# A change to a kernel

A Trainium2 kernel in raw Bass. Each change is traced through the code before it is run; then its result is given, and at the end why.

## The inputs

From the reference program:

~~~python
D_MODEL = 1024
BATCH = 1
SEQ = 256
DEPTH = 2
CHUNK = 64
Q_BLOCK = 128
LN_EPS = 1e-5
DEEPNORM_ALPHA = (2 * DEPTH) ** 0.25
DEEPNORM_BETA = (8 * DEPTH) ** -0.25
D_FF = 2816
FFN_RES = 0.5
H_A = 8
HD_A = 64
ROT_A = HD_A // 4
ROPE_THETA = 500000.0
A_W = H_A * 2 * HD_A
H_B = 16
P_B = 64
D_INNER = H_B * P_B
G_B = 2
N_B = 128
CONV_B = 4
CONV_DIM = D_INNER + 2 * G_B * N_B
H_C = 16
HD_C = 64
C_W = H_C * HD_C
N_BRANCH = 3
BR_W = 1024
_SEGMENTS = (A_W, A_W, A_W, D_INNER, CONV_DIM, H_B, C_W, C_W, C_W, N_BRANCH * D_MODEL)
SPLIT_POINTS = tuple(int(v) for v in np.cumsum(_SEGMENTS)[:-1])
N_IN = int(sum(_SEGMENTS))
DEPTH_2 = 1
D_MIX = D_MODEL
HEAD_DIM = 64
GDN_HEADS = (D_MIX // 2) // HEAD_DIM
GDN_WIDTH = GDN_HEADS * HEAD_DIM
CONV_K = 4
SWA_Q_HEADS = (D_MIX // 2) // HEAD_DIM
SWA_KV_HEADS = 2
SWA_GROUP = SWA_Q_HEADS // SWA_KV_HEADS
SWA_Q_WIDTH = SWA_Q_HEADS * HEAD_DIM
SWA_KV_WIDTH = SWA_KV_HEADS * HEAD_DIM
WINDOW = 128
BLOCK = 128
N_GROUPS = 4
def setup_inputs(seed=0):
    out = dict(first_inputs(seed))
    for name, value in second_inputs(seed + 1).items():
        if name != "x":
            out[name + "_2"] = value
    return out
def setup_inputs(seed=0):
    import zlib
    import numpy as np
    out = dict(_drawn_inputs(seed))
    spreads = {}
    factors = {'gate_bias': 8.0,
     'diff_lambda': 3.077,
     'diff_subln_g': 8.0,
     'ssm_conv_b': 7.289,
     'ssm_D': 8.0,
     'ssm_norm_g': 8.0,
     'b_ada_2': 4.749,
     'gdn_out_norm_2': 3.968,
     'q_norm_2': 8.0,
     'k_norm_2': 8.0,
     'sinks_2': 64.0,
     'b_group_2': 24.557,
     'b_router_2': 27.769}
    for name, (base, spread) in spreads.items():
        noise = np.random.default_rng([zlib.crc32(name.encode()), seed]).standard_normal(out[name].shape)
        drawn = base * np.exp(spread * noise) if base else spread * noise
        out[name] = jnp.asarray(drawn.astype(out[name].dtype))
    for name, factor in factors.items():
        out[name] = (out[name] * factor).astype(out[name].dtype)
    return out
~~~

## The kernel

This version passes the check below. Parts that the changes do not touch are left out, as marked.

~~~python
from contextlib import ExitStack
import numpy as np
import concourse.bass as bass
from concourse import mybir
F32 = mybir.dt.float32
F32R = mybir.dt.float32r
I32 = mybir.dt.int32
ACT = mybir.ActivationFunctionType
ALU = mybir.AluOpType
AX = mybir.AxisListType
P = 128
TT = 2
TOK = P * TT
D = 1024
KT = D // P
# ... lines 16 to 22 left out
RMS_EPS = 1e-6
# ... lines 24 to 35 left out
EXPERTS, GROUPS, PER_GROUP = 32, 4, 8
ROUTE = GROUPS + EXPERTS
W2 = dict(qkv=0, z=3 * G2W, ab=4 * G2W, sq=4 * G2W + 2 * H2, skv=5 * G2W + 2 * H2)
LEVELS = 6
TILES = TT + GROUPS - 1
SLOTS = TILES * P
ADA_COLS = 6 * D // (2 * LAYERS)
NS, NH = 12, 6
CHUNK_COLS = 1024
R_XBC, R_GATES, R_QKC, R_MT, R_BRT, ROOM = 2048, 5192, 6984, 7240, 13128, 17224
R_SPARE = ROOM - D
R_PERM, R_SLOTS, R_WSLOT, R_H, R_ROUTE, R_PERM_T, R_PLAN = 6144, 7424, 8064, 8192, 10240, 10624, 11904
# ... lines 48 to 63 left out
    half, c = P // 2, np.arange(P // 2)[None, :]
# ... lines 65 to 67 left out
    half = ROT_A // 2
# ... lines 69 to 83 left out
    at, cols = 0, []
# ... lines 85 to 91 left out
N_CONSTS = CONSTS["slots"][0]
def build(nc, A, out, stop=99):
# ... lines 94 to 100 left out
    def sem(name):
        return ctx.enter_context(nc.semaphore(name))
    consts = sb("consts", [P, -(-N_CONSTS // 8) * 8])
# ... lines 104 to 108 left out
    merged = sb("merged", [P, TT, D])
    hidden = sb("hidden", [P, TT * D])
    small = sb("small", [P, 256])
    gate_row = sb("gate_row", [P, D])
    vecs = sb("vecs", [P, 1536])
    room = sb("room", [P, ROOM])
    ps = ctx.enter_context(nc.psum_tensor("ps", [P, 8, 512], F32))
    def const(name, rows=P):
        at, n = CONSTS[name]
        return consts[0:rows, at:at + n]
    ident = const("ident")
    def view(t, at, *dims):
        n = int(np.prod(dims))
        names = " ".join(f"d{i}" for i in range(len(dims)))
        return t[:, at:at + n].rearrange(f"p ({names}) -> p {names}", **{f"d{i}": d for i, d in enumerate(dims)})
# ... lines 124 to 128 left out
    tok_hi, tok_lo = over("tok_hi", [P, TT, D], "hidden"), over("tok_lo", [P, TT, D], "merged")
    perm = over("perm", [P, TT, SLOTS], "room", R_PERM)
# ... lines 131 to 140 left out
    def bc(ap, shape):
        return ap.to_broadcast(shape) if not isinstance(shape, int) else ap.to_broadcast([shape])
    def view_bank(b, *dims):
        names = " ".join(f"d{i}" for i in range(len(dims)))
        n = int(np.prod(dims))
        return ps[:, b, 0:n].rearrange(f"p ({names}) -> p {names}", **{f"d{i}": d for i, d in enumerate(dims)})
    full = [sem(f"full{s}") for s in range(NS)]
    rounded, split, used = sem("rounded"), sem("split"), sem("used")
    evac_act, evac_dve = sem("evac_act"), sem("evac_dve")
    pow_asked, pow_done = sem("pow_asked"), sem("pow_done")
    feat_turned, feat_rounded, feat_split = sem("to_features"), sem("feat_rounded"), sem("feat_split")
# ... lines 152 to 154 left out
        chunks = halves = evac_act = evac_dve = turns = powers = sums = 0
        pair = 1
        released = {0: (), 1: ()}
    plan = Counted()
    stream = []
    class Chunk:
        def __init__(self, pieces, cols=CHUNK_COLS):
# ... lines 162 to 189 left out
    def tick_dve(dve, c, i=None):
        if c.n + NH < len(stream):
            split_chunk(dve, stream[c.n + NH], i)
# ... lines 193 to 226 left out
        def __init__(self, src, dst):
            self.src, self.dst = src, dst
            self.number = plan.turns
            plan.turns += 1
        def value(self, kp):
            return 4 * self.number + kp + 1
# ... lines 233 to 241 left out
        def act(self, act, kp, bank):
            act.wait_ge(feat_turned, self.value(kp))
            nc.scalar.copy(self.dst[0][:, 2 * kp:2 * kp + 2, :], view_bank(bank, 2, TOK)).then_inc(feat_rounded, 1)
        def dve(self, dve, kp, bank):
            dve.wait_ge(feat_rounded, self.value(kp))
            k = slice(2 * kp, 2 * kp + 2)
            nc.vector.tensor_tensor(self.dst[1][:, k, :], view_bank(bank, 2, TOK), self.dst[0][:, k, :], ALU.subtract).then_inc(feat_split, 1)
    class TileTurn:
        def __init__(self):
            self.number = plan.turns
            plan.turns += 1
        def value(self, n):
            return 4 * self.number + n + 1
# ... lines 255 to 257 left out
        def bank(self, t, half):
            return 2 * t + half
        def parts(self, t, half):
            return [part[:, 4 * half:4 * half + 4, t * P:(t + 1) * P] for part in xT]
        def pe(self, pe, t, half):
            for kk in range(4):
                k = 4 * half + kk
                ins = pe.transpose(ps[:, self.bank(t, half), kk * P:(kk + 1) * P], x[:, t, k * P:(k + 1) * P], ident)
            ins.then_inc(feat_turned, 1)
        def act(self, act, t, half):
            act.wait_ge(feat_turned, self.value(2 * t + half))
            nc.scalar.copy(self.parts(t, half)[0], view_bank(self.bank(t, half), 4, P)).then_inc(feat_rounded, 1)
        def dve(self, dve, t, half):
            dve.wait_ge(feat_rounded, self.value(2 * t + half))
            hi_part, lo_part = self.parts(t, half)
            nc.vector.tensor_tensor(lo_part, view_bank(self.bank(t, half), 4, P), hi_part, ALU.subtract).then_inc(feat_split, 1)
    class TurnPair:
        def __init__(self, turn, half):
            self.turn, self.half = turn, half
            self.pair = plan.pair
            self.released = plan.released[self.pair]
            plan.released[self.pair] = ((feat_split, turn.value(2 * half + 1)),)
# ... lines 280 to 285 left out
        def act(self, act):
            for j in range(2):
                self.turn.act(act, 2 * self.half + j, 4 + 2 * self.pair + j)
        def dve(self, dve):
            for j in range(2):
                self.turn.dve(dve, 2 * self.half + j, 4 + 2 * self.pair + j)
    class Dense:
        def __init__(self, kind, w, col, n, stat, dst=None, gate=None, banks=None, evacs=(1, 1)):
# ... lines 294 to 317 left out
        def pe(self, pe, c, half, tiles=(0, 1)):
# ... lines 319 to 401 left out
    class Gated:
        LAST = 0
        def __init__(self, units, gate_up, down_rows, weight=None, gate=None, free=None, peeled=0, gap=None):
# ... lines 405 to 420 left out
        def gate_pieces(self, u, c):
            def pieces(slot, i):
                t = view(raw[slot], 0, 2, 2 * UF)
                gate, up = self.gate_up(u if i is None else i * 2 + u, 2 * c)
# ... lines 425 to 431 left out
        def await_sum(self, eng, t):
            if t == 0:
                eng.wait_ge(acc_ready, self.sum)
            else:
                eng.wait_ge(used, self.done)
        def halves(self, u, t, i):
            return (0 if i is None else i * 4) + (self.n + 2 * u + t + 1)
        def bank(self, u, t):
            return (6 if u == 0 else 4) + t
# ... lines 441 to 446 left out
        def pairs_of_units(self, eng, unit, last=None):
# ... lines 448 to 502 left out
        def pe(self, pe, before, norm):
            def gate_up(u, i, which=range(4)):
                for c in which:
                    self.chunk_products(pe, u, i, c, (0, 1))
# ... lines 507 to 604 left out
        def gated(self, dve, u, t, i):
            dve.wait_ge(sil_done, self.halves(u, t, i))
            if u:
                dve.wait_ge(hid_turned, self.halves(u - 1, t, i))
            nc.vector.tensor_tensor(hid[:, t, :], sil[:, t, :], ps[:, self.bank(u, t), UF:2 * UF], ALU.mult).then_inc(hid_done, 1)
# ... lines 610 to 678 left out
    cols2 = vecs[:, 1360:1432]
    mod_flat = vecs[:, 1300:1348]
    mod = view(vecs, 1300, 6, KT)
    scales = view(vecs, 1432, 2, KT)
    class ModulationPieces:
# ... lines 684 to 687 left out
        acc = room[:, KT * ADA_COLS:(KT + 1) * ADA_COLS]
        gaps = 0
        TILES = ADA_COLS // P
# ... lines 691 to 703 left out
    class Gap:
        BANK = 5
        def __init__(self):
            self.first = pieces.gaps
            pieces.gaps += 1
            self.number = pieces.gaps
            plan.released[0] = ((pieces.copied, self.number),)
# ... lines 711 to 733 left out
                ins = pe.matmul(ps[:, self.BANK, tile:tile + 1], pieces.acc[:, tile * P:(tile + 1) * P], const("ones")[:, 0:1], start=True, stop=True)
            if part:
                ins.then_inc(pieces.summed, 1)
        def dve(self, dve):
            dve.wait_ge(pieces.summed, self.number)
            n = pieces.TILES
            nc.vector.tensor_copy(mod_flat[:, self.first * n:(self.first + 1) * n], ps[:, self.BANK, 0:n]).then_inc(pieces.copied, 1)
    norm_par = sem("norm_par")
    ln_added, ln_squared, ln_done = (sem(f"ln_{n}") for n in ("added", "squared", "done"))
    class Norm:
        def __init__(self, l, nth, source, r, g, b, before, gap, turned=True):
# ... lines 745 to 758 left out
        def add(self, dve, t):
            self.source.await_sum(dve, t)
            acc = ps[:, 2 * t:2 * t + 2, :].rearrange("p a b -> p (a b)")
# ... lines 762 to 782 left out
        def power(self, pool, t):
            pool.wait_ge(pow_asked, self.power_of(t))
            nc.gpsimd.tensor_tensor(small[:, 32 + t:33 + t], small[:, 30 + t:31 + t], const("minus_half")[:, 0:1], ALU.pow).then_inc(pow_done, 1)
        def turn(self, pe, t, half):
# ... lines 787 to 794 left out
        def square(self, act, t):
# ... lines 796 to 806 left out
    class Merge:
        def __init__(self, l, nth, r):
            self.l, self.nth, self.r = l, nth, r
            self.wb = A["w_branch"][l:l + 1, r].rearrange("z k n -> (z k) n")
            self.gates = merged if nth == 0 else view(room, R_GATES, TT, D)
            self.gate, self.branch = [], []
# ... lines 813 to 820 left out
        def added(self, half):
# ... lines 822 to 847 left out
    class DiffAttention:
# ... lines 849 to 851 left out
        w_turned, wT_done, out_done, squared, ready = (sem(f"a_{n}") for n in ("w_turned", "wT", "out", "squared", "ready"))
        BANK_Q, BANK_K, BANK_S = 0, 1, 2
        qkv = view(room, 0, 3, TT, D)
# ... lines 855 to 867 left out
        def __init__(self, l):
            self.l = l
            plan.powers += 1
            self.power = plan.powers
# ... lines 872 to 876 left out
        def pool(self, pool):
            pool.wait_ge(pow_asked, self.power)
            nc.gpsimd.tensor_tensor(self.st[:, 32:48], self.st[:, 16:32], const("minus_half")[:, 0:16], ALU.pow).then_inc(pow_done, 1)
# ... lines 880 to 1008 left out
    class StickBreaking:
# ... lines 1010 to 1015 left out
        lg = [view(room, R_GATES + 768 * j, 3, 2, P) for j in range(2)]
# ... lines 1017 to 1019 left out
        def __init__(self, l):
            self.l = l
# ... lines 1022 to 1033 left out
        def sums(self, pe, j):
# ... lines 1035 to 1038 left out
            ones, from_ = self.sum_ones[:, 0:P], self.sum_ones[:, P:2 * P]
# ... lines 1040 to 1108 left out
    class Convolve:
        first, added, done = sem("conv_first"), sem("conv_added"), sem("conv_done")
        count = 0
        def __init__(self, src, dst, taps, bias):
            self.src, self.dst, self.taps, self.bias = src, dst, taps, bias
            self.n = Convolve.count
            Convolve.count += CONV_GROUPS
# ... lines 1116 to 1141 left out
    class Scan:
# ... lines 1143 to 1146 left out
        spread, seg = sem("b_spread"), sem("b_seg")
# ... lines 1148 to 1167 left out
        def __init__(self, l):
            self.l = l
            plan.powers += 1
            self.power = plan.powers
            self.convolve = Convolve(xbc, self.conv, self.cw, True)
# ... lines 1173 to 1189 left out
        def pool(self, pool):
            pool.wait_ge(pow_asked, self.power)
            nc.gpsimd.tensor_tensor(self.st[:, 8:12], self.st[:, 4:8], const("minus_half")[:, 0:4], ALU.pow).then_inc(pow_done, 1)
# ... lines 1193 to 1227 left out
        def bank(self, q):
            return 2 - 2 * (q % 2)
# ... lines 1230 to 1310 left out
                V.tensor_tensor(o3[:, 0:3:2, :], c3[:, 0:3:2, :], bc(const("upto").unsqueeze(1), [P, 2, P]), ALU.mult)
# ... lines 1312 to 1323 left out
        def dve_weights(self, dve, q):
            dve.wait_ge(self.exped, self.nth(q))
            c_b = self.cbm[:, q // 2, :].rearrange("p (b n) -> p b n", b=3)
            nc.vector.tensor_tensor(self.e[q % 2], self.e[q % 2], bc(c_b.unsqueeze(2), [P, 3, 4, P]), ALU.mult).then_inc(self.weighed, 1)
# ... lines 1328 to 1353 left out
    class OutProduct:
        def __init__(self, l, w):
# ... lines 1356 to 1369 left out
        def await_sum(self, eng, t):
            if t == 0:
                eng.wait_ge(acc_ready, self.sum)
            else:
                eng.wait_ge(used, self.done)
        def pe(self, pe, which, tiles=(0, 1)):
# ... lines 1376 to 1388 left out
    class Mixer:
        STICK = 5
        def __init__(self, l, turn_x):
# ... lines 1392 to 1396 left out
            qkv, qk_c, v_c = DiffAttention.qkv, StickBreaking.qk, StickBreaking.v
# ... lines 1398 to 1836 left out
    def ffn(l, w_in, w_out, gate, before, gap):
        v_in = layer_of(A[w_in], l).rearrange("(k p) n -> p k n", p=P)
        v_out = layer_of(A[w_out], l)
        def gate_up(u, k):
            v = v_in[:, k:k + 2, :]
            return v[:, :, bass.ds(u * UF, UF)], v[:, :, bass.ds(u * UF + FF, UF)]
        def down_rows(u, c):
            return v_out[bass.ds(u * UF + c * P, P), :]
        return Gated(UNITS, gate_up, down_rows, gate=gate, free=(pieces.copied, before.number) if before else (pieces.turned, 2) if gap.first == 0 else None, gap=gap)
    turn_x = ToFeatures(x, xT)
    class Layer:
        def __init__(self, l, before, gap):
# ... lines 1849 to 1873 left out
        def act(self, act):
            self.ffn1.act(act, self.norm1)
            self.mixer.act(act, self.norm2)
            self.ffn2.act(act, self.norm3)
# ... lines 1878 to 1913 left out
    layers = []
# ... lines 1915 to 1921 left out
    def power(nth):
        return powers_before + nth + 1
# ... lines 1924 to 1926 left out
    router_w = view(vecs, 352, KT, ROUTE)
    router_b = vecs[:, 640:676]
# ... lines 1929 to 1934 left out
    gates2 = ln_par
# ... lines 1936 to 1941 left out
        for t in range(TT):
            pool.dma_start(pos_i[:, t:t + 1], A["positions_2"][:, t * P:(t + 1) * P].rearrange("b p -> p b")).then_inc(cols_par, 16)
# ... lines 1944 to 1950 stand in the diff
                    ins = pe.matmul(ps[:, 2 * g + k // 4, (k % 4) * P:(k % 4 + 1) * P], mod[:, 2 + 3 * g, k:k + 1].to_broadcast([P, P]), ident,
                                    start=True, stop=True)
            ins.then_inc(self.spread, 1)
        def act(self, act):
            act.wait_ge(self.spread, self.SPREAD)
            nc.scalar.copy(gates2.rearrange("p a b -> p (a b)"), ps[:, 0:4, :].rearrange("p a b -> p (a b)")).then_inc(self.spread, 1)
        def dve(self, dve):
            V = nc.vector
            dve.drain()
# ... lines 1960 to 1970 stand in the diff
            self.number = plan.turns
            plan.turns += 1
        def value(self, kp):
            return 4 * self.number + kp + 1
# ... lines 1975 to 1988 stand in the diff
        def power_at(self, t):
            return power(self.power) if t else layers[-1].norm3.power_of(0) + 1
        def power_tile(self, pool, t):
            pool.wait_ge(pow_asked, self.power_at(t))
            nc.gpsimd.tensor_tensor(small[:, 4 + t:5 + t], small[:, 2 + t:3 + t], const("minus_half")[:, 0:1], ALU.pow).then_inc(pow_done, 1)
        def norm_tile(self, dve, t):
            dve.wait_ge(pow_done, self.power_at(t))
            for q in range(4):
                c = slice(q * D // 4, (q + 1) * D // 4)
                nc.vector.tensor_scalar(merged[:, t, c], x[:, t, c], small[:, 4 + t:5 + t], None, ALU.mult).then_inc(self.normed, 1)
        def square(self, act, t):
# ... lines 2000 to 2002 left out
            nc.scalar.activation(self.h.rearrange("p k n -> p (k n)")[:, t * D:(t + 1) * D], x[:, t, :], ACT.Square, accum_out=small[:, t:t + 1]).then_inc(self.squared, 1)
        def split_features(self, dve):
            V = nc.vector
            for kp in range(4):
                k = slice(2 * kp, 2 * kp + 2)
                dve.wait_ge(feat_rounded, self.value(kp))
                V.tensor_copy(xT[0][:, k, :], self.h[:, k, :])
# ... lines 2010 to 2073 stand in the diff
    kv_s = view(room, 5200, TT, 2 * KV2 * HD2)
    w_2 = A["w_in_2"].rearrange("z k n -> (z k) n")
    mod_mix = Modulate(0, 0)
    class DeltaRule:
# ... lines 2078 to 2081 left out
        CW, TOKEN0, SQUARED, AB_LOG, BETA, EXPS, GATE, OUT_SQUARED = 1, 2, 3, 4, 5, 6, 7, 8
# ... lines 2083 to 2137 left out
            nc.gpsimd.tensor_tensor(self.rs_, self.ss, const("minus_half")[:, 0:32], ALU.pow).then_inc(pow_done, 1)
# ... lines 2139 to 2163 left out
                nc.gpsimd.tensor_tensor(self.rs_[:, c], self.ss[:, c], const("minus_half")[:, 0:H2], ALU.pow).then_inc(pow_done, 1)
# ... lines 2165 to 2531 left out
    class Project:
        def __init__(self):
# ... lines 2534 to 2549 left out
        def tick_dve(self, dve, b, *chunks):
            for c in chunks:
                if b.chunks[c].n + NH < self.last:
                    tick_dve(dve, b.chunks[c])
        def pe(self, pe):
# ... lines 2555 to 2560 stand in the diff
            self.chunks_pe(pe, self.sq, range(2))
            delta.pe_tokens(pe, 0)
# ... lines 2563 to 2577 left out
        def act(self, act):
            qkv = self.qkv
# ... lines 2580 to 2604 left out
            delta.act_exps(act)
            modulation.act(act)
            self.z.evacuate_act(act)
# ... lines 2608 to 2614 stand in the diff
                conv.dve(dve, g, 1)
                self.tick_dve(dve, qkv[g + 1], 1)
                conv.dve(dve, g, 2)
# ... lines 2618 to 2637 left out
    class TurnBranches(ToFeatures):
        ORDER = (2, 3, 0, 1)
        def value(self, kp):
            return 4 * self.number + self.ORDER.index(kp) + 1
    class WindowAttention:
        squared, normed, scaled, roped, gated = (sem(f"s_{n}") for n in ("squared", "normed", "scaled", "roped", "gated"))
# ... lines 2644 to 2648 left out
        half = HD2 // 2
# ... lines 2650 to 2654 left out
        junk = view(xT_lo_work, 0, TT * (H2 + KV2), HD2)
# ... lines 2656 to 2659 left out
        ang, turns = (view(sil[:, i, :], 0, 2, TT, HD2 // 2) for i in range(2))
        turn = TurnBranches(br, brT)
# ... lines 2662 to 2765 left out
            nc.gpsimd.tensor_tensor(self.rs_, self.ss, const("minus_half")[:, 0:20], ALU.pow).then_inc(self.normed, 1)
# ... lines 2767 to 2830 left out
        def dve_peaks(self, dve, g, tiles=(0, 1)):
# ... lines 2832 to 2850 left out
        def dve_out(self, dve, g):
# ... lines 2852 to 2854 left out
            for t in range(TT):
                ins = nc.vector.tensor_tensor(br[:, t, G2W + 256 * g:G2W + 256 * (g + 1)].rearrange("p (h d) -> p h d", d=HD2), o[:, t],
                                              bc(self.inv[g][:, t, :].unsqueeze(2), [P, self.GQ, HD2]), ALU.mult)
# ... lines 2858 to 2865 stand in the diff
        hot = view(room, R_ROUTE + 100, TT, GROUPS)
        cnt = view(room, R_ROUTE + 120, TT, PER_GROUP)
        prod = view(room, R_ROUTE + 160, TT, GROUPS, PER_GROUP)
        ing, hot1, hot2, tmp = (view(room, R_ROUTE + 256 + 16 * i, TT, PER_GROUP) for i in range(4))
# ... lines 2870 to 2876 left out
        weights = view(room, R_WSLOT, TILES, PER_GROUP)
        def __init__(self, turn):
            self.turn = turn
            self.gathers = plan.turns
            plan.turns += 3
        def gathered(self, n):
            return 4 * self.gathers + n
        def load(self, pool):
            at, n = CONSTS["slots"]
# ... lines 2886 to 2906 stand in the diff
                for n, (t, src) in enumerate(parts):
                    ins = pe.matmul(ps[:, k // 2, k % 2 * TOK:(k % 2 + 1) * TOK], src[:, t, k * P:(k + 1) * P], perm[:, t, 0:TOK], start=(n == 0), stop=(n == 3))
                if k % 2:
                    ins.then_inc(feat_turned, 1)
            pe.wait_ge(self.chosen, self.SLOTTED_ALL)
            for k in range(KT):
                if 2 <= k < 6:
                    pe.wait_ge(feat_rounded, self.gathered(k - 1))
                elif k >= 6:
                    pe.wait_ge(feat_rounded, self.gathered(4 + k - 5))
# ... lines 2917 to 2930 stand in the diff
                    ins = pe.transpose(ps[:, 2 + i % 4 // 2, i % 2 * TOK + t * P:i % 2 * TOK + (t + 1) * P], perm[:, t, i * P:(i + 1) * P].bitcast(F32), ident)
            ins.then_inc(slots_turned, 1)
# ... lines 2933 to 2940 left out
        def act(self, act):
            act.wait_ge(self.chosen, self.MAXED)
            nc.scalar.activation(self.sub, self.sub, ACT.Exp).then_inc(self.softened, 1)
        def act_soft(self, act):
            act.wait_ge(self.chosen, self.DIFFED)
# ... lines 2946 to 2948 left out
        def act_first(self, act):
            for k in range(KT):
                act.wait_ge(feat_turned, self.gathered(k // 2 + 1))
                ins = self.affine(Modulate.h[:, k, :], ps[:, k // 2, k % 2 * TOK:(k % 2 + 1) * TOK], k)
                if k % 2:
                    ins.then_inc(feat_rounded, 1)
        def act_rest(self, act, ks):
            for k in ks:
                act.wait_ge(feat_turned, self.gathered(4 + k + 1))
                self.affine(rank_h[:, :, k, :], view_bank(self.bank(k), GROUPS - 1, P), k).then_inc(feat_rounded, 1)
        def first_of(self, dve, hot, values, top, n):
# ... lines 2960 to 2962 left out
            for t in range(TT):
                V.tensor_tensor_scan(self.cnt[:, t, 0:n], const("ones")[:, 0:n], hot[:, t, :], 0.0, ALU.mult, ALU.add)
            dve.drain()
# ... lines 2966 to 2973 stand in the diff
            dve.drain()
            V.tensor_tensor(self.sub, gl, bc(self.gm.unsqueeze(2), [P, TT, GROUPS]), ALU.subtract).then_inc(self.chosen, 1)
            self.first_of(dve, self.hot, gl, self.gm, GROUPS).then_inc(self.chosen, 1)
# ... lines 2977 to 2985 left out
            dve.wait_ge(self.counted, self.COUNTED)
# ... lines 2987 to 3038 left out
        def dve_combine(self, dve):
            V = nc.vector
            dve.wait_ge(self.softened, 1)
            V.tensor_reduce(self.gs, self.sub, AX.X, ALU.add)
            dve.wait_ge(self.softened, 2)
# ... lines 3044 to 3050 left out
            dve.drain()
            V.tensor_tensor(self.hot1, self.hot1, bc(self.w1.unsqueeze(2), [P, TT, PER_GROUP]), ALU.mult)
# ... lines 3053 to 3061 stand in the diff
            plan.sums += 1
            self.sum, self.turn = plan.sums, turn
            w = A["w_out_2"].rearrange("z k n -> (z k) n")
# ... lines 3065 to 3075 stand in the diff
                w = ch.parts(2, 512)
                if tiles[0] == 0:
                    pe.wait_ge(split, ch.n + 1)
                    pe.wait_ge(feat_split, self.turn.value(c))
# ... lines 3080 to 3083 left out
                if tiles[-1] == 1:
                    ins.then_inc(used, 1)
            return ins
        def pe(self, pe):
            window.pe_branches(pe, (2, 3))
# ... lines 3089 to 3095 stand in the diff
                round_chunk(act, ch)
        def round_below(self, act):
# ... lines 3098 to 3102 left out
        def act(self, act):
            for ch in self.chunks[0:2]:
                tick_act(act, ch)
        def dve(self, dve):
            tick_dve_next(dve, self.chunks[0])
            tick_dve(dve, self.chunks[1])
    slots_turned, slotsT_done = sem("slots_turned"), sem("slotsT_done")
    y_gated, y_rounded, y_split, returned, x_done = (sem(n) for n in ("y_gated", "y_rounded", "y_split", "returned", "x_done"))
    class Experts:
        TURN_SLOTS, TURN_LAST, RETURN = 10, 12, 27
        REST = 2
        def __init__(self, router):
# ... lines 3115 to 3128 left out
        def gate_pieces(self, u, c):
            def pieces(slot, i):
                t = view(raw[slot], 0, 2, 2 * UF)
                gate, up = (self.expert(n, u)[:, 2 * c:2 * c + 2, :] for n in ("w_gate_2", "w_up_2"))
# ... lines 3133 to 3145 left out
        def bank(self, u, j):
            return (6 if u == 0 else 4) + self.place(u, j)
# ... lines 3148 to 3165 left out
        def gate_up(self, pe, u, which=range(4)):
# ... lines 3167 to 3211 left out
        def down_last(self, pe):
            u = EXPERTS - 1
            pe.wait_ge(hidT_done, self.half(u, 0))
            for half in range(2):
                for c, ch in enumerate(self.Dn[u]):
# ... lines 3217 to 3219 left out
                    if half == 1:
                        ins.then_inc(used, 1)
# ... lines 3222 to 3225 left out
        def bring_back(self, pe, t, half, tiles):
            for i in tiles:
                for part in (y_hi[i], y_lo[i]):
                    ins = pe.matmul(ps[:, self.sum_bank(t, half), :], permT[:, i, t * P:(t + 1) * P], part[:, half * 512:(half + 1) * 512],
                                    start=(i == 0 and part is y_hi[0]), stop=(i == TILES - 1 and part is y_lo[i]), skip_group_check=True)
            return ins
# ... lines 3232 to 3242 stand in the diff
                self.gate_up(pe, u)
                self.down(pe, u - 1)
# ... lines 3245 to 3262 left out
        def act(self, act):
            router = self.router
# ... lines 3265 to 3300 left out
        def dve(self, dve):
            V, router = nc.vector, self.router
# ... lines 3303 to 3305 left out
            def gate_sums(u):
                dve.wait_ge(used, self.Dn[u][-1].used)
                for tile in self.tiles(u):
                    b = self.sums(tile)
                    V.tensor_tensor(y_sum[tile][:], ps[:, b:b + 2, :].rearrange("p a b -> p (a b)"), gates2[:, 1, :], ALU.mult).then_inc(y_gated, 1)
            def split_sums(tile):
                dve.wait_ge(y_rounded, tile + 1)
                V.tensor_tensor(y_lo[tile][:], y_sum[tile][:], y_hi[tile][:], ALU.subtract).then_inc(y_split, 1)
            router.dve(dve)
            router.dve_first(dve)
            for n in range(NH):
# ... lines 3317 to 3319 left out
                elif n == 2:
                    router.dve_combine(dve)
# ... lines 3322 to 3328 stand in the diff
                    if u:
                        dve.wait_ge(hid_turned, self.half(u, j) - 2)
# ... lines 3331 to 3339 left out
                for j in range(len(self.tiles(u))):
                    at = self.place(u, j)
                    dve.wait_ge(hidT_rounded, self.half(u, j))
                    V.tensor_tensor(hidT[1][:, at], ps[:, 6 + at, 0:UF].rearrange("p (k n) -> p k n", k=2), hidT[0][:, at], ALU.subtract).then_inc(hidT_done, 1)
# ... lines 3344 to 3346 left out
            for half in range(2):
# ... lines 3348 to 3350 left out
                else:
                    dve.wait_ge(used, self.Dn[-1][-1].used)
                V.tensor_tensor(y_sum[tile][:, cols], ps[:, self.sums(tile) + half, :], gates2[:, 1, cols], ALU.mult).then_inc(y_gated, 1)
                dve.wait_ge(y_rounded, TILES + half)
                V.tensor_tensor(y_lo[tile][:, cols], y_sum[tile][:, cols], y_hi[tile][:, cols], ALU.subtract).then_inc(y_split, 1)
            for half in range(2):
                cols = slice(half * 512, (half + 1) * 512)
                for t in range(TT):
# ... lines 3359 to 3365 stand in the diff
    SECOND = [(mod_mix, proj_2, delta, out_2, mod_ffn, experts)]
    in_par, warm_set = sem("in_par"), sem("warm_set")
# ... lines 3368 to 3373 left out
    def _(sp):
        sp.dma_start(ident, A["shape_constants"][:, 0:P]).then_inc(in_par, 16)
# ... lines 3376 to 3382 left out
        for n, (half, t) in enumerate((half, t) for half in range(2) for t in range(TT)):
# ... lines 3384 to 3388 left out
    def _(pe):
# ... lines 3390 to 3394 left out
        for kp in range(4):
# ... lines 3396 to 3406 left out
    def _(act):
        for half in range(2):
# ... lines 3409 to 3411 left out
        for kp in range(4):
# ... lines 3413 to 3424 left out
    def _(dve):
        nc.vector.memset(warm, 0.0).then_inc(warm_set, 1)
        for kp in range(4):
# ... lines 3428 to 3438 left out
    def _(pool):
# ... lines 3440 to 3470 left out
~~~

## The check

Each version is built for the chip and then run in the instruction-level simulator with its race detector on. The run must end, and the outputs must be finite and agree with the reference within bounds. A version can fail by a data race, a semaphore race, a deadlock, NaN or inf, wrong values, a read of memory that it has not written, or a refusal by the build. The simulator fills memory that was never written with NaN and refuses most reads of bytes that still belong to an earlier tile.

## Change 1, to the kernel above

~~~diff
--- before.py
+++ after.py
@@ -1944,7 +1944,7 @@
     COLS_PAR = 16 * 12
     class Modulation:
         spread = sem("mod_spread")
-        SPREAD, COPIED = 1, 2
+        READY, SPREAD, COPIED = 1, 2, 3
         def pe(self, pe):
             for g in range(2):
                 for k in range(KT):
@@ -1960,11 +1960,12 @@
             V.tensor_tensor(mod_flat, mod_flat, cols2[:, KT:7 * KT], ALU.add)
             dve.drain()
             for g in range(2):
-                V.scalar_tensor_tensor(out=scales[:, g, :], in0=mod[:, 1 + 3 * g, :], scalar=1.0, in1=cols2[:, (7 + g) * KT:(8 + g) * KT],
-                                       op0=ALU.add, op1=ALU.mult)
+                ins = V.scalar_tensor_tensor(out=scales[:, g, :], in0=mod[:, 1 + 3 * g, :], scalar=1.0, in1=cols2[:, (7 + g) * KT:(8 + g) * KT],
+                                             op0=ALU.add, op1=ALU.mult)
+            ins.then_inc(self.spread, 1)
     modulation = Modulation()
     class Modulate:
-        added, squared, normed, tok_rounded = sem("mod_added"), sem("mod_squared"), sem("mod_normed"), sem("mod_tok_rounded")
+        squared, normed = sem("mod_squared"), sem("mod_normed")
         h = view(room, 8192, KT, TOK)
         def __init__(self, g, power):
             self.g, self.power = g, power
@@ -1975,14 +1976,6 @@
         def await_k(self, pe, k, tiles):
             if k % 2 == 0:
                 pe.wait_ge(feat_split, self.value(k // 2))
-        def add_gated(self, dve, gate):
-            for t in range(TT):
-                acc = ps[:, 2 * t:2 * t + 2, :].rearrange("p a b -> p (a b)")
-                out_2.await_sum(dve, t)
-                nc.vector.tensor_tensor(merged[:, t, :], gates2[:, gate, :], acc, ALU.mult)
-                dve.drain()
-                nc.vector.tensor_tensor(x[:, t, :], x[:, t, :], merged[:, t, :], ALU.add).then_inc(self.added, 1)
-            dve.drain()
         def ask(self, dve, t):
             dve.wait_ge(self.squared, t + 1)
             nc.vector.tensor_scalar(small[:, 2 + t:3 + t], small[:, t:t + 1], 1.0 / D, RMS_EPS, ALU.mult, ALU.add).then_inc(pow_asked, 1)
@@ -2010,64 +2003,117 @@
                 dve.drain()
                 V.tensor_tensor(xT[1][:, k, :], self.h[:, k, :], xT[0][:, k, :], ALU.subtract).then_inc(feat_split, 1)
         def dve(self, dve):
-            V = nc.vector
-            if self.g == 0:
-                self.norm_tile(dve, 1)
-                self.split_features(dve)
-                for u in (-2, -1):
-                    for c in layers[-1].ffn2.Dn[u]:
-                        tick_dve(dve, c)
-                return
-            self.add_gated(dve, 0)
-            dve.wait_ge(self.squared, 3)
-            V.tensor_scalar(small[:, 2:4], small[:, 0:2], 1.0 / D, RMS_EPS, ALU.mult, ALU.add).then_inc(pow_asked, 1)
-            dve.wait_ge(pow_done, power(self.power))
-            for q in range(4):
-                c = slice(q * D // 4, (q + 1) * D // 4)
-                for t in range(TT):
-                    ins = V.tensor_scalar(merged[:, t, c], x[:, t, c], small[:, 4 + t:5 + t], None, ALU.mult)
-                ins.then_inc(self.normed, 1)
-            for t in range(TT):
-                dve.wait_ge(self.tok_rounded, t + 1)
-                V.tensor_tensor(tok_lo[:, t, :], merged[:, t, :], tok_hi[:, t, :], ALU.subtract).then_inc(feat_split, 2)
+            self.norm_tile(dve, 1)
+            self.split_features(dve)
+            for u in (-2, -1):
+                for c in layers[-1].ffn2.Dn[u]:
+                    tick_dve(dve, c)
         def pool(self, pool):
-            if self.g == 0:
-                self.power_tile(pool, 1)
-                return
-            pool.wait_ge(pow_asked, power(self.power))
-            nc.gpsimd.tensor_tensor(small[:, 4:6], small[:, 2:4], const("minus_half")[:, 0:2], ALU.pow).then_inc(pow_done, 1)
+            self.power_tile(pool, 1)
         def turn_pair(self, pe, kp, t):
             for kk in range(2):
                 k, at = 2 * kp + kk, kk * TOK + t * P
                 ins = pe.transpose(ps[:, kp, at:at + P], merged[:, t, k * P:(k + 1) * P], ident)
             return ins
         def pe(self, pe):
-            if self.g == 0:
-                for kp in range(4):
-                    pe.wait_ge(self.normed, kp + 1)
-                    self.turn_pair(pe, kp, 0)
+            router.shifts(pe)
             for kp in range(4):
-                pe.wait_ge(self.normed, 4 * self.g + 4 + kp + 1)
-                if self.g:
-                    self.turn_pair(pe, kp, 0)
+                pe.wait_ge(self.normed, kp + 1)
+                self.turn_pair(pe, kp, 0)
+            for kp in range(4):
+                pe.wait_ge(self.normed, 4 + kp + 1)
                 self.turn_pair(pe, kp, 1).then_inc(feat_turned, 1)
         def act(self, act):
-            if self.g:
-                for t in range(TT):
-                    act.wait_ge(self.added, t + 1)
-                    ins = nc.scalar.activation(self.h.rearrange("p k n -> p (k n)")[:, t * D:(t + 1) * D], x[:, t, :], ACT.Square, accum_out=small[:, t:t + 1])
-                ins.then_inc(self.squared, 1)
-            else:
-                self.square(act, 1)
+            self.square(act, 1)
             for k in range(KT):
                 act.wait_ge(feat_turned, self.value(k // 2))
                 ins = nc.scalar.activation(self.h[:, k, :], ps[:, k // 2, (k % 2) * TOK:(k % 2 + 1) * TOK], ACT.Identity,
                                            bias=mod[:, 3 * self.g, k:k + 1], scale=scales[:, self.g, k:k + 1])
                 if k % 2:
                     ins.then_inc(feat_rounded, 1)
-            if self.g:
-                for t in range(TT):
-                    nc.scalar.copy(tok_hi[:, t, :], merged[:, t, :]).then_inc(self.tok_rounded, 1)
+    class Residual:
+        added, squared, tok_rounded = sem("res_added"), Modulate.squared, sem("res_tok_rounded")
+        SQUARED = TT
+        h = Modulate.h
+        junk = view(room, 0, TT, D)
+        ms, r = small[:, 2:4], small[:, 4:6]
+        def __init__(self, power):
+            self.powers = (power, power + 1)
+            self.number = plan.turns
+            plan.turns += 1
+        def value(self, t, half):
+            return 4 * self.number + 2 * t + half + 1
+        def bank(self, t, half):
+            return 4 + 2 * t + half
+        def cols(self, half):
+            return slice(half * 512, (half + 1) * 512)
+        def turn_half(self, pe, t, half):
+            pe.wait_ge(self.added, 2 * t + half + 1)
+            for kk in range(4):
+                k = 4 * half + kk
+                ins = pe.transpose(ps[:, self.bank(t, half), kk * P:(kk + 1) * P], x[:, t, k * P:(k + 1) * P], ident)
+            ins.then_inc(feat_turned, 1)
+        def pe(self, pe):
+            self.turn_half(pe, 1, 0)
+            router.logits(pe, 0, range(0, 5))
+            self.turn_half(pe, 1, 1)
+            router.logits(pe, 0, range(5, KT))
+            router.logits(pe, 1, range(KT))
+        def square(self, act, t, cols, at):
+            nc.scalar.activation(self.junk[:, t, cols], x[:, t, cols], ACT.Square, accum_out=small[:, at:at + 1]).then_inc(self.squared, 1)
+        def copy_half(self, act, t, half):
+            act.wait_ge(feat_turned, self.value(t, half))
+            nc.scalar.copy(self.h[:, 4 * half:4 * half + 4, t * P:(t + 1) * P], view_bank(self.bank(t, half), 4, P)).then_inc(feat_rounded, 1)
+        def act(self, act):
+            act.wait_ge(self.added, 2)
+            self.square(act, 0, slice(0, D), 0)
+            act.wait_ge(self.added, 3)
+            self.square(act, 1, self.cols(0), 1)
+            for half in range(2):
+                self.copy_half(act, 0, half)
+            self.copy_half(act, 1, 0)
+            act.wait_ge(self.added, 4)
+            self.square(act, 1, self.cols(1), 6)
+            self.copy_half(act, 1, 1)
+            for t in range(TT):
+                act.wait_ge(pow_done, power(self.powers[t]))
+                nc.scalar.mul(tok_hi[:, t, :], x[:, t, :], self.r[:, t:t + 1]).then_inc(self.tok_rounded, 1)
+        def gated(self, dve, t, half):
+            out_2.await_half(dve, t, half)
+            nc.vector.tensor_tensor(merged[:, t, self.cols(half)], gates2[:, 0, self.cols(half)], ps[:, 2 * t + half, :], ALU.mult)
+        def add(self, dve, t, half):
+            c = self.cols(half)
+            nc.vector.tensor_tensor(x[:, t, c], x[:, t, c], merged[:, t, c], ALU.add).then_inc(self.added, 1)
+        def dve(self, dve):
+            V = nc.vector
+            for half in range(2):
+                self.gated(dve, 0, half)
+            dve.drain()
+            for half in range(2):
+                self.add(dve, 0, half)
+            self.gated(dve, 1, 0)
+            dve.drain()
+            self.add(dve, 1, 0)
+            dve.wait_ge(self.squared, self.SQUARED + 1)
+            V.tensor_scalar(self.ms[:, 0:1], small[:, 0:1], 1.0 / D, RMS_EPS, ALU.mult, ALU.add).then_inc(pow_asked, 1)
+            self.gated(dve, 1, 1)
+            dve.drain()
+            self.add(dve, 1, 1)
+            dve.wait_ge(self.squared, self.SQUARED + 2)
+            V.tensor_scalar(small[:, 7:8], small[:, 1:2], float(D * RMS_EPS), None, ALU.add)
+            dve.drain()
+            dve.wait_ge(self.squared, self.SQUARED + 3)
+            V.tensor_scalar(self.ms[:, 1:2], small[:, 6:7], small[:, 7:8], 1.0 / D, ALU.add, ALU.mult).then_inc(pow_asked, 1)
+        def pool(self, pool):
+            for t in range(TT):
+                pool.wait_ge(pow_asked, power(self.powers[t]))
+                nc.gpsimd.tensor_tensor(self.r[:, t:t + 1], self.ms[:, t:t + 1], const("minus_half")[:, 0:1], ALU.pow).then_inc(pow_done, 1)
+            pool.drain()
+            for t in range(TT):
+                pool.wait_ge(self.tok_rounded, t + 1)
+                nc.gpsimd.tensor_scalar(merged[:, t, :], x[:, t, :], self.r[:, t:t + 1], None, ALU.mult)
+                pool.drain()
+                nc.gpsimd.tensor_tensor(tok_lo[:, t, :], merged[:, t, :], tok_hi[:, t, :], ALU.subtract).then_inc(feat_split, 2)
     z_2 = view(room, 0, TT, G2W)
     q_s = view(room, 1024, TT, G2W)
     ab_2 = view(room, 2048 + CT * (TOK + CONV - 1), TT, 2 * H2)
@@ -2555,6 +2601,7 @@
             delta.pe_taps(pe)
             self.chunks_pe(pe, self.qkv[0], range(4))
             pe.wait_ge(delta.act_step, delta.CW)
+            pe.wait_ge(router.shifts_done, 1)
             self.chunks_pe(pe, self.qkv[1], range(4))
             self.chunks_pe(pe, self.qkv[2], range(4))
             self.chunks_pe(pe, self.skv, range(3))
@@ -2608,7 +2655,9 @@
         def dve(self, dve):
             qkv, conv = self.qkv, delta.convolve
             window.angles(dve)
-            self.tick_dve(dve, qkv[0], 0, 1, 2, 3)
+            self.tick_dve(dve, qkv[0], 0, 1)
+            router.dve_shifts(dve)
+            self.tick_dve(dve, qkv[0], 2, 3)
             qkv[0].evacuate_dve(dve)
             for g in range(2):
                 self.tick_dve(dve, qkv[g + 1], 0)
@@ -2858,8 +2907,10 @@
             if g == KV2 - 1:
                 ins.then_inc(self.ready, 1)
     class Router:
-        counted, chosen, softened = (sem(f"r_{n}") for n in ("counted", "chosen", "softened"))
-        LOGITS, COUNTED, WEIGHED = 1, 2, 3
+        counted, chosen, softened, shifts_done = (sem(f"r_{n}") for n in ("counted", "chosen", "softened", "shifts"))
+        SHIFTED, LOGITS, COUNTED, WEIGHED, WEIGHED_ALL = 1, 2, 4, 5, 6
+        scaled = view(vecs, 860, KT, ROUTE)
+        shift = vecs[:, 1150:1150 + ROUTE]
         MAXED, HOT, BASE, SLOTTED, SLOTTED_ALL, DIFFED, COMBINED, WEIGHTS = range(1, 9)
         lg = view(room, R_ROUTE, TT, ROUTE)
         sub = view(room, R_ROUTE + 80, TT, GROUPS)
@@ -2886,21 +2937,36 @@
             pool.dma_start(self.slots, A["shape_constants"][:, at:at + n]).then_inc(cols_par, 16)
         def bank(self, k):
             return (4 + k) if k < 2 else k - 2 if k < 6 else k - 2
+        def shifts(self, pe):
+            pe.wait_ge(modulation.spread, modulation.READY)
+            for k in range(KT):
+                ins = pe.matmul(ps[:, 6, 0:ROUTE], mod[:, 3, k:k + 1].to_broadcast([P, P]), router_w[:, k, :], start=(k == 0), stop=(k == KT - 1))
+            ins.then_inc(self.counted, 1)
+        def dve_shifts(self, dve):
+            V = nc.vector
+            dve.wait_ge(self.counted, self.SHIFTED)
+            V.tensor_tensor(self.shift, ps[:, 6, 0:ROUTE], router_b, ALU.add)
+            V.tensor_tensor(self.scaled, router_w, bc(scales[:, 1, :].unsqueeze(2), [P, KT, ROUTE]), ALU.mult).then_inc(self.shifts_done, 1)
+        def logits(self, pe, t, ks):
+            for k in ks:
+                if k % 4 == 0:
+                    pe.wait_ge(feat_rounded, self.turn.value(t, k // 4))
+                ins = pe.matmul(ps[:, t, 0:ROUTE], Modulate.h[:, k, t * P:(t + 1) * P], self.scaled[:, k, :],
+                                start=(k == 0), stop=(k == KT - 1))
+            if ks[-1] == KT - 1:
+                ins.then_inc(self.counted, 1)
+        def keep_busy(self, pe, n):
+            for _ in range(n):
+                pe.matmul(ps[:, 7, :], const("ones"), consts[:, 0:512], start=True, stop=True)
         def pe(self, pe):
-            h = Modulate.h
-            for t in range(TT):
-                for k in range(KT):
-                    if t == 0 and k % 2 == 0:
-                        pe.wait_ge(feat_rounded, self.turn.value(k // 2))
-                    ins = pe.matmul(ps[:, 4, t * ROUTE:(t + 1) * ROUTE], h[:, k, t * P:(t + 1) * P], router_w[:, k, :], start=(k == 0), stop=(k == KT - 1))
-            ins.then_inc(self.counted, 1)
+            self.keep_busy(pe, 1)
             pe.wait_ge(self.chosen, self.HOT)
-            pe.matmul(ps[:, 5, 0:GROUPS], const("upto"), self.hot[:, 0, :], start=True, stop=True)
-            pe.matmul(ps[:, 5, GROUPS:2 * GROUPS], const("upto"), self.hot[:, 1, :], start=True, stop=False)
-            pe.matmul(ps[:, 5, GROUPS:2 * GROUPS], const("ones"), self.hot[:, 0, :], start=False, stop=True)
-            pe.matmul(ps[:, 5, 2 * GROUPS:3 * GROUPS], const("ones"), self.hot[:, 0, :], start=True, stop=False)
-            pe.matmul(ps[:, 5, 2 * GROUPS:3 * GROUPS], const("ones"), self.hot[:, 1, :], start=False, stop=True).then_inc(self.counted, 1)
-            pe.wait_ge(feat_split, self.turn.value(3))
+            counts = ps[:, 5, 0:3 * GROUPS]
+            pe.matmul(counts[:, 0:2 * GROUPS], const("upto"), self.hot.rearrange("p t g -> p (t g)"), start=True, stop=False, skip_group_check=True)
+            pe.matmul(counts[:, GROUPS:3 * GROUPS], const("ones"), bc(self.hot[:, 0:1, :], [P, TT, GROUPS]), start=False, stop=False, skip_group_check=True)
+            pe.matmul(counts[:, 2 * GROUPS:3 * GROUPS], const("ones"), self.hot[:, 1, :], start=False, stop=True, skip_group_check=True).then_inc(self.counted, 1)
+            self.keep_busy(pe, 4)
+            pe.wait_ge(feat_split, self.turn.value(1, 1))
             pe.wait_ge(self.chosen, self.SLOTTED)
             parts = [(t, s) for t in range(TT) for s in (tok_hi, tok_lo)]
             for k in range(KT):
@@ -2917,14 +2983,16 @@
                 for n, (t, src) in enumerate(parts):
                     ins = pe.matmul(ps[:, self.bank(k), 0:3 * P], src[:, t, k * P:(k + 1) * P], perm[:, t, TOK:SLOTS], start=(n == 0), stop=(n == 3))
                 ins.then_inc(feat_turned, 1)
-        def weigh(self, pe):
-            pe.wait_ge(self.chosen, self.COMBINED)
-            pe.wait_ge(feat_rounded, self.gathered(4 + 6))
-            for i in range(TILES):
+        def weigh(self, pe, tiles):
+            if tiles[0] == 0:
+                pe.wait_ge(self.chosen, self.COMBINED)
+                pe.wait_ge(feat_rounded, self.gathered(4 + 6))
+            for i in tiles:
                 for t in range(TT):
-                    ins = pe.matmul(ps[:, 3, i * PER_GROUP:(i + 1) * PER_GROUP], perm[:, t, i * P:(i + 1) * P].bitcast(F32), self.hot1[:, t, :],
+                    ins = pe.matmul(ps[:, 3 if i < TT else 2, i * PER_GROUP:(i + 1) * PER_GROUP], perm[:, t, i * P:(i + 1) * P].bitcast(F32), self.hot1[:, t, :],
                                     start=(t == 0), stop=(t == TT - 1))
-            ins.then_inc(self.counted, 1)
+            if tiles[-1] in (TT - 1, TILES - 1):
+                ins.then_inc(self.counted, 1)
         def turn_slots(self, pe, tiles):
             for i in tiles:
                 for t in range(TT):
@@ -2966,8 +3034,11 @@
             return V.scalar_tensor_tensor(out=hot, in0=self.cnt[:, :, 0:n], scalar=1.0, in1=hot, op0=ALU.is_equal, op1=ALU.mult)
         def dve(self, dve):
             V = nc.vector
-            dve.wait_ge(self.counted, self.LOGITS)
-            V.tensor_tensor(self.lg, view_bank(4, TT, ROUTE), bc(router_b.unsqueeze(1), [P, TT, ROUTE]), ALU.add)
+            for t in range(TT):
+                dve.wait_ge(self.counted, self.LOGITS + t)
+                dve.wait_ge(pow_done, power(self.turn.powers[t]))
+                V.scalar_tensor_tensor(out=self.lg[:, t, :], in0=ps[:, t, 0:ROUTE], scalar=self.turn.r[:, t:t + 1],
+                                       in1=self.shift, op0=ALU.mult, op1=ALU.add)
             dve.drain()
             gl = self.lg[:, :, 0:GROUPS]
             V.tensor_reduce(self.gm, gl, AX.X, ALU.max)
@@ -3053,9 +3124,10 @@
             V.tensor_tensor(self.hot2, self.hot2, bc(self.w2.unsqueeze(2), [P, TT, PER_GROUP]), ALU.mult)
             dve.drain()
             V.tensor_tensor(self.hot1, self.hot1, self.hot2, ALU.add).then_inc(self.chosen, 1)
-        def dve_weights(self, dve):
-            dve.wait_ge(self.counted, self.WEIGHED)
-            nc.vector.tensor_copy(self.weights, view_bank(3, TILES, PER_GROUP)).then_inc(self.chosen, 1)
+        def dve_weights(self, dve, tiles):
+            dve.wait_ge(self.counted, self.WEIGHED if tiles[0] == 0 else self.WEIGHED_ALL)
+            i = slice(tiles[0], tiles[-1] + 1)
+            nc.vector.tensor_copy(self.weights[:, i], view_bank(3 if tiles[0] == 0 else 2, TILES, PER_GROUP)[:, i]).then_inc(self.chosen, 1)
             dve.drain()
     class SecondOut:
         def __init__(self, turn):
@@ -3065,11 +3137,11 @@
             self.order = [(o, c) for kh in (1, 0) for o in range(2) for c in (2 * kh, 2 * kh + 1)]
             self.chunks = [Chunk(column_pieces(w, o * 512, 512, 2 * c, 2)) for o, c in self.order]
             self.done = self.chunks[-1].used
-        def await_sum(self, eng, t):
+        def await_half(self, eng, t, half):
             if t == 0:
                 eng.wait_ge(acc_ready, self.sum)
             else:
-                eng.wait_ge(used, self.done)
+                eng.wait_ge(used, self.done if half else self.chunks[5].used)
         def products(self, pe, which, tiles):
             for j in which:
                 (o, c), ch = self.order[j], self.chunks[j]
@@ -3089,7 +3161,10 @@
             self.products(pe, range(4), (0, 1))
             window.pe_branches(pe, (0, 1))
             self.products(pe, range(4, 8), (0,)).then_inc(acc_ready, 1)
-            self.products(pe, range(4, 8), (1,))
+            self.products(pe, range(4, 7), (1,))
+            mod_ffn.turn_half(pe, 0, 0)
+            mod_ffn.turn_half(pe, 0, 1)
+            self.products(pe, (7,), (1,))
         def round_above(self, act):
             assert [c.hi_slot for c in self.chunks[0:NH]] == [3, 4, 5, 0, 1, 2]
             for ch in self.chunks[0:3]:
@@ -3232,11 +3307,15 @@
         def pe(self, pe):
             self.router.pe(pe)
             self.gate_up(pe, 0)
-            self.router.weigh(pe)
+            self.router.weigh(pe, range(TT))
             pe.wait_ge(feat_rounded, self.router.gathered(12))
-            self.gate_up(pe, 1, range(0, 2))
+            self.gate_up(pe, 1, range(0, 1))
+            self.router.weigh(pe, range(2, 4))
+            self.gate_up(pe, 1, range(1, 2))
             self.turn_hidden(pe, 0)
+            self.router.weigh(pe, range(4, 5))
             self.gate_up(pe, 1, range(2, 4))
+            pe.wait_ge(self.router.chosen, self.router.WEIGHTS + 1)
             self.down(pe, 0)
             self.turn_hidden(pe, 1)
             for u in range(2, EXPERTS):
@@ -3322,7 +3401,9 @@
             for u, before, after in self.order():
                 ticks(before)
                 if u == 0:
-                    router.dve_weights(dve)
+                    router.dve_weights(dve, range(TT))
+                elif u == 1:
+                    router.dve_weights(dve, range(TT, TILES))
                 for j, tile in enumerate(self.tiles(u)):
                     at = self.place(u, j)
                     dve.wait_ge(sil_done, self.half(u, j))
@@ -3359,7 +3440,7 @@
                     dve.wait_ge(returned, 2 * half + t + 1)
                     V.tensor_tensor(x[:, t, cols], x[:, t, cols], ps[:, self.sum_bank(t, half), :], ALU.add).then_inc(x_done, 1)
     window = WindowAttention()
-    mod_ffn = Modulate(1, 4)
+    mod_ffn = Residual(4)
     router = Router(mod_ffn)
     out_2 = SecondOut(window.turn)
     experts = Experts(router)
~~~

### Trace

**Step 1, the hunks.**
- Modulation: counts become READY 1, SPREAD 2, COPIED 3; DVE increments `spread` after `scales`.
- Modulate: its g=1 branches go; `pe` begins with `router.shifts`.
- Residual is new: banks 4-7 for raw transposes, `junk` at room 0..2047, `h`, `small` columns 0-7, `tok_hi`, `tok_lo`, two powers.
- Project: PE waits for `shifts_done`; DVE gains `dve_shifts`.
- Router: `scaled` and `shift` at vecs 860..1147 and 1150..1185; bank 6 shifts, bank 0/1 logits, bank 5 counts, bank 7 filler; `counted` 1..6.
- SecondOut: half-wise waits, and transposes before product 7 of tile 1.
- Experts: `weigh` split into banks 3 and 2; `chosen` reaches 9.

**Step 2, `spread`.** Could PE's own increment meet the READY wait? `shifts` waits for READY at the head of `mod_mix.pe`, and `Modulation.pe` runs later, in the projection. DVE gives 1, PE then 2, ACT waits at 2 and gives 3. Only the second `scalar_tensor_tensor` increments; the Vector queue is strict FIFO and the increment is engine-attached. DVE rereads `scales` in `dve_shifts` only after `counted` 1, which PE raises after READY. The values agree.

**Step 3, `shifts` and its consumer.** lhsT is `mod[:, 3, k]` broadcast, so each output row is the sum of shift times weight. `shift` adds `router_b`; `scaled` multiplies the weights by `scales[:, 1]`. Logits become r·(x·scaled)+shift, equal to the former normalise, modulate, project. `scaled` occupies 8·36 = 288 columns, ending at 1148, and `shift` ends at 1186, below `mod_flat` at 1300 and above `router_b`'s end at 676. Lines 1929-1934 that may name columns between are left out. PE reads `scaled` much later, after `shifts_done` 1. Bank 6 is protected from `qkv[1]` by that wait; the banks of `qkv[0]` and the taps are not printed. DVE blocks on `counted` 1 after splitting ticks 0 and 1; PE reached `shifts` before `mod_mix`'s transposes, which the projection needs anyway, so there is no cycle.

**Step 4, product order against half-wise adds.** `order` is j=0,1: half 0; 2,3: half 1; 4,5: half 0; 6,7: half 1. Tile 0 finishes with `acc_ready`. For tile 1, half 0 is final after j=5, matching `self.chunks[5].used`; half 1 after j=7, matching `done`. PE runs j=4,5,6 of tile 1, then waits for `added` 1 and 2, which DVE gives from tile 0 alone. Then j=7. DVE's `gated(1,1)` waits for j=7, and nothing before j=7 needs it. While PE writes bank 3 with j=6, DVE reads bank 2. Distinct banks.

**Step 5, banks 4-7.** Are the branch transposes evacuated? `products` for tile 0 waits `feat_split` up to the last c, so DVE's evacuation of every branch pair is finished before `turn_half(0,·)`. Bank 4+2t+half gives 4,5,6,7.

**Step 6, ACT and DVE waits in Residual.** ACT: `added` 2, square t=0; `added` 3, square half 0 of t=1; three copies; `added` 4; last square; last copy. DVE gives `added` 1,2 then 3, then waits `squared` 3. The base is 2, since mod_mix squares twice. PE after j=7: `turn_half(1,0)` needs `added` 3; logits need copy (0,0); `turn_half(1,1)` needs `added` 4, for which DVE needs `squared` 3 and `done`. ACT's copy (1,0) needs `turn_half(1,0)`, issued before any logits. No cycle. The last waits, `squared` 4 and 5, follow `added` 3 and 4.

The mean for t=1 is (s6 + (s1 + D·eps))/D, correct; a drain stands before the pointer scalar `small[:, 7:8]` is read. The Trainium skill's VectorE page warns that its per-op pipeline flush is no visibility fence without a wait; here an explicit `dve.drain()` and the later `squared` wait intervene.

**Step 7, logits.** Tile t writes bank t; banks 0 and 1 were read by `gated(0,·)` before `added` 2. In `range(0, 5)` k=0 and k=4 wait for both copies; `range(5, KT)` needs none. `counted` becomes 2, then 3, matching `LOGITS + t`. The DVE read also waits for `pow_done` 4+t. One PSUM tensor input, one SBUF input and a pointer scalar is a legal mix.

**Step 8, tokens on Pool.** `tok_lo` lies over `merged`. Does Pool overwrite a live `merged`? `tok_rounded` 1 follows, in ACT order, the wait for `added` 4, so all DVE adds are complete. Pool writes x·r, drains, subtracts in place elementwise. All operands are SBUF. Each Q7 core stays on its own partitions. ACT's writing of `tok_hi` is also after `added` 4, hence after the last product. Pool adds 2+2 to `feat_split`; PE's wait is `value(1, 1)` = 4n+4, both tiles. Earlier DVE increments precede through `added`; later ones follow PE's gather.

**Step 9, `junk`.** Room 0..2047 holds `z_2` and `q_s`. Their results enter the branches that tile 0's products already consumed, before `added` 2. Whether anything PE still reads for tile 1 lies there depends on `brT`, whose line is left out; `R_BRT` at 13128 names a distant region.

**Step 10, counts in bank 5.** The first matmul starts and writes columns 0:8, clearing the bank's bits on all quadrants. The second, without start, adds to 4:8 and overwrites 8:12, whose bits are clear; the third adds to 8:12. The Trainium skill's PSUM page states exactly this per-column rule. Column sums equal the former five matmuls. The moving [P,2,4] carries eight columns into eight. Bank 5's transpose was copied before tile 0's logits finished. Bank 7's filler follows `feat_rounded` of copy (1,1), awaited at t=1, k=4; 512 fp32 fill one bank.

**Step 11, `weigh`.** Tiles 0-1 use bank 3, freed by k=5, `gathered(10)`. Tiles 2-4 use bank 2, freed by k=4, `gathered(9)`. `counted` 5 then 6. DVE takes bank 3 at u=0 and bank 2 at u=1, giving `chosen` 8 and 9; PE waits for 9 before `down(pe, 0)` can reuse either. Does DVE's u=1 wait block PE? PE reaches `weigh(4)` needing the first chunks of u=1 and hidden u=0, both supplied earlier by DVE. Unit 0 is computed before the `gathered(12)` wait for the rest tiles, and its gating needs only the first two weights.

**Step 12, power numbers.** `Residual(4)` takes 4 and 5; asks and answers each come once per tile in order. The constructors printed show no other holder of 5, though the delta's are left out.

**Step 13, forecast.** No printed line yields a fault. The riskiest access is Pool's write of `merged` under live adds, closed by `act.wait_ge(self.added, 4)` ahead of `tok_rounded`. Residual doubt lies in unprinted owners of vecs 860..1185, `small` 6-7 and early bank 6. A pass is expected.

Verdict before the run: it passes the check (chance of passing: 75 in 100).

### Result

The version passed the check.

## Why change 1 passed

A near version failed with a data race:

~~~text
PsumBankConflict: PSUM bank conflict (core 0): DVE READ(ps) and the earlier PE WRITE(ps) both use PSUM bank 0, partitions 0-31, and nothing orders them: the earlier instruction is PE instruction #9428 and engine DVE is only synchronized with PE instructions through #9420.
Prior Instruction I-12133 :  PE Matmult out=[dt.float32@ps_set+36:[[4096, 128], [1, 36]]] in=[dt.float32@vecs_set+1112:[[1536, 128], [1, 36]], dt.float32@room_set+10112:[[17224, 128], [1, 128]]] start_tensor_calc=False stop_tensor_calc=True tile_size=(128, 128) tile_position=(0, 0)  update:S[r_counted]++1
[cut]
~~~

From that version to this one (the hunks that bear on the fault; one other is left out):

~~~diff
--- before.py
+++ after.py
@@ -2910,5 +2910,4 @@
         counted, chosen, softened, shifts_done = (sem(f"r_{n}") for n in ("counted", "chosen", "softened", "shifts"))
         SHIFTED, LOGITS, COUNTED, WEIGHED, WEIGHED_ALL = 1, 2, 4, 5, 6
-        LOGIT_BANK = 0
         scaled = view(vecs, 860, KT, ROUTE)
         shift = vecs[:, 1150:1150 + ROUTE]
@@ -2953,5 +2952,5 @@
                 if k % 4 == 0:
                     pe.wait_ge(feat_rounded, self.turn.value(t, k // 4))
-                ins = pe.matmul(ps[:, self.LOGIT_BANK, t * ROUTE:(t + 1) * ROUTE], Modulate.h[:, k, t * P:(t + 1) * P], self.scaled[:, k, :],
+                ins = pe.matmul(ps[:, t, 0:ROUTE], Modulate.h[:, k, t * P:(t + 1) * P], self.scaled[:, k, :],
                                 start=(k == 0), stop=(k == KT - 1))
             if ks[-1] == KT - 1:
@@ -2991,5 +2990,5 @@
             for i in tiles:
                 for t in range(TT):
-                    ins = pe.matmul(ps[:, 3, i * PER_GROUP:(i + 1) * PER_GROUP], perm[:, t, i * P:(i + 1) * P].bitcast(F32), self.hot1[:, t, :],
+                    ins = pe.matmul(ps[:, 3 if i < TT else 2, i * PER_GROUP:(i + 1) * PER_GROUP], perm[:, t, i * P:(i + 1) * P].bitcast(F32), self.hot1[:, t, :],
                                     start=(t == 0), stop=(t == TT - 1))
             if tiles[-1] in (TT - 1, TILES - 1):
@@ -3039,5 +3038,5 @@
                 dve.wait_ge(self.counted, self.LOGITS + t)
                 dve.wait_ge(pow_done, power(self.turn.powers[t]))
-                V.scalar_tensor_tensor(out=self.lg[:, t, :], in0=ps[:, self.LOGIT_BANK, t * ROUTE:(t + 1) * ROUTE], scalar=self.turn.r[:, t:t + 1],
+                V.scalar_tensor_tensor(out=self.lg[:, t, :], in0=ps[:, t, 0:ROUTE], scalar=self.turn.r[:, t:t + 1],
                                        in1=self.shift, op0=ALU.mult, op1=ALU.add)
             dve.drain()
@@ -3129,5 +3128,5 @@
             dve.wait_ge(self.counted, self.WEIGHED if tiles[0] == 0 else self.WEIGHED_ALL)
             i = slice(tiles[0], tiles[-1] + 1)
-            nc.vector.tensor_copy(self.weights[:, i], view_bank(3, TILES, PER_GROUP)[:, i]).then_inc(self.chosen, 1)
+            nc.vector.tensor_copy(self.weights[:, i], view_bank(3 if tiles[0] == 0 else 2, TILES, PER_GROUP)[:, i]).then_inc(self.chosen, 1)
             dve.drain()
     class SecondOut:
~~~

The easiest break is the tile-wise logits. DVE reads tile 0 after `dve.wait_ge(self.counted, self.LOGITS + t)` at 2, while PE may still be running tile 1's matmuls. `ps[:, t, 0:ROUTE]` puts the tiles in banks 0 and 1, so no bank is shared.

The near version kept both tiles in `LOGIT_BANK = 0`, in column ranges 0:36 and 36:72. The message's matmul is tile 1, k=7: output +36, `vecs` 860 + 7·36 = 1112, `room` 8192 + 7·256 + 128 = 10112, with the `r_counted` increment. DVE was synchronized through #9420 and the write is #9428, a gap of eight: tile 1's eight matmuls. The DVE read is likely tile 0's `scalar_tensor_tensor`.

The rule is the PSUM page's: two engines must not touch one bank and quadrant unordered, even at disjoint columns. The message agrees. Before this change DVE waited once, after both tiles were written.

`weigh` has the same shape: the near version left all five tiles in bank 3, while this one uses `3 if i < TT else 2` in the write and `3 if tiles[0] == 0 else 2` in the read. The printed message does not report that second conflict.

On a chip. No chip run of this version is shown, and a pass in the simulator leaves that open.

The trace in hindsight. The forecast was right. Step 7 decided it with "Tile t writes bank t", but never asked what DVE reads while PE writes tile 1; distinct banks are the protection, so the pass is only partly explained. Step 11 likewise lists banks 3 and 2 without that question. False: step 7, "waits for `pow_done` 4+t"; `power` returns `powers_before + nth + 1`, so the value is `powers_before` + 5 + t. Not shown: step 13, "The riskiest access is Pool's write"; the near run failed at the split logits bank instead. Step 9 rested on left-out lines. The result settles, for the simulator, the doubts over vecs 860..1185, `small` 6-7, early bank 6, `junk` and the power numbers.

To carry over. When one PSUM result is split so a reader starts on the first part while TensorE writes the rest, check that the parts lie in different banks: disjoint columns of one bank on the same partitions still conflict.
